# Hybrid transformer layer: gated delta rule, sliding-window attention, feed-forward and per-layer embedding

A Trainium2 kernel in Tile, and a series of changes to it. Each change is traced through the code, then its result is given.

The kernel processes 1024 prompt tokens and 64 sample tokens as columns in three chunks `CH`, with weights and activations split into high and low F32R parts so that each GEMM of `gemm_steps` sums three products in PSUM. `next_w` streams weight tiles in the order of `order`: `w_load` fetches them by DMA, and `w_split` makes `hi` and `lo` in two slots each. After `ple` and `x_norm` come beta and decay gates, keys, triangular solves and features, then sliding-window attention, the delta-rule heads, the output projection and the feed-forward blocks. During attention the generator `attend` is advanced by numbered steps, so `scores`, `spread` and `values` of successive blocks interleave with the matmuls of `gate_tile`. Results pass between phases through DRAM tiles such as `obd` and `mixd`, and Tile derives the semaphores and slot waits from the tile accesses.

## The inputs

The reference program's inputs, by name, type and shape:

~~~text
x_prompt: float32 [1, 1024, 1024]
x_sample: float32 [8, 8, 1024]
cache_conv: float32 [1, 8, 3, 3072]
state_gdn: float32 [1, 8, 8, 128, 128]
cache_swa_k: float32 [1, 8, 128, 4, 64]
cache_swa_v: float32 [1, 8, 128, 4, 64]
p_prompt: float32 [1, 1, 1024, 256]
p_sample: float32 [1, 8, 8, 256]
norm_mix: float32 [1, 1024]
w_in: float32 [1, 1024, 7696]
conv_w: float32 [1, 4, 3072]
a_log: float32 [1, 8]
dt_bias: float32 [1, 8]
gdn_norm: float32 [1, 128]
q_norm: float32 [1, 64]
k_norm: float32 [1, 64]
attn_sinks: float32 [1, 16]
w_out: float32 [1, 1024, 1024]
norm_ffn: float32 [1, 1024]
w_up: float32 [1, 1024, 4096]
w_down: float32 [1, 4096, 1024]
norm_ple: float32 [1, 1024]
w_ple_gate: float32 [1, 1024, 1024]
w_ple_proj: float32 [1, 256, 1024]
~~~

## The kernel

This version passes the check below. Parts that the changes do not touch are left out, as marked.

~~~python
from contextlib import ExitStack
import numpy as np
import concourse.bass as bass
import concourse.tile as tile
from concourse import mybir
from concourse._compat import with_exitstack
F32 = mybir.dt.float32
F32R = mybir.dt.float32r
AF = mybir.ActivationFunctionType
ALU = mybir.AluOpType
AX = mybir.AxisListType
PSUM = bass.MemoryType.PSUM
DRAM = bass.MemoryType.DRAM
P = 128
NP = 1024
NS = 64
T = NP + NS
NB = 8
KT = 8
H = 8
CH = ((0, 384), (384, 384), (768, 320))
RAWW = 3 + NP + NB * 11
CONVW = RAWW - 3
EPS = 1e-6
NEG = -1e30
NUP = 32
WIN_ORDER = list(range(8, 16)) + [40, 42, 41, 43] + list(range(32, 40)) + list(range(52, 60))
# ... lines 28 to 31 left out
def hybrid_layer(ctx: ExitStack, tc: tile.TileContext, d):
    nc = tc.nc
    act = nc.scalar.activation
    tt = nc.vector.tensor_tensor
    ts = nc.vector.tensor_scalar
    stt = nc.vector.scalar_tensor_tensor
    mm = nc.tensor.matmul
    dma = nc.sync.dma_start
    cp = ctx.enter_context(tc.tile_pool(name="cp", bufs=1))
    wp = ctx.enter_context(tc.tile_pool(name="wp", bufs=2))
    xp = ctx.enter_context(tc.tile_pool(name="xp", bufs=8))
    sm = ctx.enter_context(tc.tile_pool(name="sm", bufs=2))
    dr = ctx.enter_context(tc.tile_pool(name="dr", bufs=1, space=DRAM))
    pg = ctx.enter_context(tc.tile_pool(name="pg", bufs=3, space=PSUM))
    pn = ctx.enter_context(tc.tile_pool(name="pn", bufs=1, space=PSUM))
    pt_ = ctx.enter_context(tc.tile_pool(name="pt_", bufs=2, space=PSUM))
    pc_ = ctx.enter_context(tc.tile_pool(name="pc_", bufs=2, space=PSUM))
    def pool(stack, name, bufs=1, **kw):
        return stack.enter_context(tc.tile_pool(name=name, bufs=bufs, reuse_waits="tile", **kw))
    def psn():
        return pn.tile([P, 512], F32, name="psn", tag="psn")
    def pst():
        return pt_.tile([P, 512], F32, name="pst", tag="pst")
    def psc():
        return pc_.tile([P, 512], F32, name="psc", tag="psc")
    late = []
    def const(name, shape):
        t = cp.tile(shape, F32, name=name, tag=name)
        late.append((t, d[name]))
        return t
    cst = const("cst", [P, 5, P])
    ident, tri, half, ones, maskq = (cst[:, i] for i in range(5))
    c64 = const("c64", [NS, 200])
    tris, blks, maskqs = (c64[:, i * 64 : i * 64 + 64] for i in range(3))
# ... lines 66 to 71 left out
    vec = cp.tile([P, 32], F32, name="vec")
    late.append((vec, d["vec"].broadcast_to([P, 32])))
    alog, dtb, sinks = vec[:, 0:8], vec[:, 8:16], vec[:, 16:32]
    pwr = cp.tile([P, 64], F32, name="pwr")
    nc.vector.memset(pwr, -0.5)
    sel = cp.tile([P, 4], F32R, name="sel")
    gn05, qn8 = cp.tile([P, 1], F32, name="gn05"), cp.tile([P, 1], F32, name="qn8")
    nsink = cp.tile([P, 16], F32, name="nsink")
    def load_constants():
        for t, src in late:
            dma(t, src)
        act(sel, self32, AF.Copy)
        ts(out=gn05, in0=par[:, 24:25], scalar1=0.5, scalar2=None, op0=ALU.mult)
        ts(out=qn8, in0=par[:, 25:26], scalar1=0.125, scalar2=None, op0=ALU.mult)
        ts(out=nsink, in0=sinks, scalar1=-1.0, scalar2=None, op0=ALU.mult)
    order = [(d["wpp"][u], 1024) for u in range(2)] + [(d["wba"], 128)]
    order += [(d["win"][f], 1024) for f in WIN_ORDER]
    order += [(d["wout"][f], 1024) for f in range(KT)]
    for b in range(NUP // 4):
        order += [(d["wup"][4 * b + j], 1024) for j in range(4)] + [(d["wdn"][b, u], 1024) for u in range(4)]
    order += [(d["wpg"][f], 1024) for f in range(KT)]
    wst = dict(raw=[], split=[], used=0)
    def w_load():
        if len(wst["raw"]) < len(order):
            src, n = order[len(wst["raw"])]
            raw = wp.tile([P, 1024], F32, name="wr", tag="wr", bufs=3)
            dma(raw[:, :n], src)
            wst["raw"].append((raw, n))
    def w_split():
        i = len(wst["split"])
        if i < len(order):
            raw, n = wst["raw"][i]
            hi = wp.tile([P, 1024], F32R, name="wh", tag="wh")
            lo = wp.tile([P, 1024], F32R, name="wl", tag="wl")
            rv, hv, lv = raw[:, :n], hi[:, :n], lo[:, :n]
            if n == 128:
                rv = rv.rearrange("p (k m) -> p k m", m=16)
                both = hi[:, :256].rearrange("p (k m) -> p k m", m=32)
                hv, lv = both[:, :, 0:16], both[:, :, 16:32]
            act(hv, rv, AF.Copy)
            (nc.gpsimd if i > 1 else nc.vector).tensor_tensor(lv, rv, hv.bitcast(F32), ALU.subtract)
            wst["split"].append((hi, lo))
    def next_w():
        i = wst["used"]
        wst["used"] += 1
        while len(wst["raw"]) < min(i + 3, len(order)):
            w_load()
        while len(wst["split"]) < min(i + 2, len(order)):
            w_split()
        return wst["split"][i]
    def gemm(wcol, M, rhs, evac, inter=False):
        for _ in gemm_steps(wcol, M, rhs, evac, inter):
            pass
    side = []
    def flush():
        while side:
            side.pop(0)()
    def gemm_steps(wcol, M, rhs, evac, inter=False):
        n = len(rhs)
        def part(ps, k, c0, w):
            a, b = wcol(k)
            h, l = rhs[k]
            mm(ps[:M, :w], a, h[:, c0 : c0 + w], start=(k == 0), stop=False)
            mm(ps[:M, :w], a, l[:, c0 : c0 + w], start=False, stop=False)
            mm(ps[:M, :w], b, h[:, c0 : c0 + w], start=False, stop=(k == n - 1))
            if side:
                side.pop(0)()
        def bank():
            return pg.tile([P, 512], F32, name="ps", tag="ps")
        if inter:
            pss = [bank() for _ in CH]
            for k in range(n):
                for (c0, w), ps in zip(CH, pss):
                    part(ps, k, c0, w)
            for (c0, w), ps in zip(CH, pss):
                evac(c0, w, ps)
            return
        for c0, w in CH:
            ps = bank()
            for k in range(n):
                part(ps, k, c0, w)
            evac(c0, w, ps)
            yield
    def tile_steps(rhs, evac, M=P, inter=False):
        hi, lo = next_w()
        yield from gemm_steps(lambda k: (hi[:, k * M : k * M + M], lo[:, k * M : k * M + M]), M, rhs, evac, inter)
    def gemm_tile(rhs, evac, M=P, inter=False):
        for _ in tile_steps(rhs, evac, M, inter):
            pass
    def split_scaled(src, hi, lo, scale):
        act(hi, src, AF.Copy, scale=scale)
        stt(out=lo, in0=src, scalar=scale, in1=hi.bitcast(F32), op0=ALU.mult, op1=ALU.subtract)
    def col_rsqrt(sqs, selcols, M, mul, add, rb, np_):
        rows = rb[:M]
        def total(c0, w, hi, lo):
            ps = psc()
            mm(ps[:2, :w], selcols, hi, start=True, stop=False)
            mm(ps[:2, :w], selcols, lo, start=False, stop=True)
            act(rows[:, c0 : c0 + w], ps[:M, :w], AF.Copy)
        prev = None
        for c0, w in CH:
            sq = sqs(c0, w)
            hi = np_.tile([P, 384], F32R, name="nhi", tag="nhi", bufs=2)[:, :w]
            lo = np_.tile([P, 384], F32R, name="nlo", tag="nlo", bufs=2)[:, :w]
# ... lines 176 to 184 left out
        comp = sm.tile([P, 17], F32, name="comp", tag="comp")
# ... lines 186 to 188 left out
        dd = dr.tile([M, T], F32, name="rsd", tag=f"rsd{M}", bufs=3)
# ... lines 190 to 193 left out
    def rsqrt_pe(acc, c0, w, mul, add, rb, np_):
        n = (w + P - 1) // P
        ps = psn()
        comp = sm.tile([P, 4], F32, name="rcomp", tag="rcomp")
# ... lines 198 to 206 left out
        for c in range(n):
            m = min(P, w - c * P)
            dg = np_.tile([P, P], F32, name="dg", tag="dg", bufs=2)
# ... lines 210 to 214 left out
    def col_rsqrt_pe(acc, mul, add, rb, np_):
        for c0, w in CH:
            rsqrt_pe(acc[:, c0 : c0 + w], c0, w, mul, add, rb, np_)
    def squares(src, np_):
        def f(c0, w):
            t = np_.tile([P, 384], F32, name="nsq", tag="nsq", bufs=2)[:, :w]
            act(t, src[:, c0 : c0 + w], AF.Square)
            return t
        return f
    ppd = dr.tile([KT, P, T], F32, name="ppd")
    xs = [(xp.tile([P, T], F32R, name="xh", tag="xh"), xp.tile([P, T], F32R, name="xl", tag="xl")) for _ in range(KT)]
    with ExitStack() as st:
        pp = pool(st, "pp", 2)
        phi = pp.tile([P, 2, T], F32R, name="phi", bufs=1)
        plo = pp.tile([P, 2, T], F32R, name="plo", bufs=1)
        prhs = [(phi[:, k], plo[:, k]) for k in range(2)]
        xc = []
        for i, (c0, w) in enumerate(CH):
            raw = pp.tile([P, 2, 384], F32, name="praw", tag="praw")[:, :, :w]
# ... lines 234 to 240 left out
        for i, (c0, w) in enumerate(CH):
            t = pp.tile([P, KT, w], F32, name=f"xc{i}", bufs=1)
# ... lines 243 to 248 left out
        def x_norm(i):
            c0, w = CH[i]
            x = xc[i]
            sq = pp.tile([P, KT, 384], F32, name="xsq", tag="xsq", bufs=2)[:, :, :w]
# ... lines 253 to 260 left out
            yield
            for k in range(KT):
                hi, lo = (z[:, c0 : c0 + w] for z in xs[k])
                stt(out=x[:, k], in0=x[:, k], scalar=n_mix[:, k : k + 1], in1=rs[:, :w], op0=ALU.mult, op1=ALU.mult)
                act(hi, x[:, k], AF.Copy)
                (nc.vector if k % 4 == 0 else nc.gpsimd).tensor_tensor(lo, x[:, k], hi.bitcast(F32), ALU.subtract)
        def ple(f):
            if f % 4 == 0:
                wpl[:] = next_w()
            hi, lo = wpl
            j = f % 4
            o = pp.tile([P, T], F32, name="ppo", tag="ppo", bufs=4)
            def evac(c0, w, ps):
                act(o[:, c0 : c0 + w], ps[:, :w], AF.Copy, scale=0.5)
            gemm(lambda k: (hi[:, k * 512 + j * P : k * 512 + j * P + P], lo[:, k * 512 + j * P : k * 512 + j * P + P]),
                 P, prhs, evac)
            dma(ppd[f], o)
        wpl = [None, None]
        n0, n1, n2 = (x_norm(i) for i in range(3))
        for step in (0, 1, 2, n0, n1, n0, n0, n1, n1, 3, 4, 5, n2, n2, n2, 6, 7):
            if isinstance(step, int):
                ple(step)
            else:
                next(step, None)
    actx = ctx.enter_context(ExitStack())
    lp = pool(actx, "lp")
    cache = lp.tile([P, 24, NB, 3], F32, name="cache")
    dma(cache, d["cachec"])
    cstate = lp.tile([P, 24, 27], F32, name="cstate")
    def evac_to(dst):
        def f(c0, w, ps):
            act(dst[:, c0 : c0 + w], ps[:, :w], AF.Copy)
        return f
    def small(name, n, parts=P, **kw):
        return lp.tile([parts, n], F32, name=name, tag=name, **kw)
    gc, ngc, egl, ekd, emid, gex, nre, wsc, egls = (
        small(n, 64) for n in ("gc", "ngc", "egl", "ekd", "emid", "gex", "nre", "wsc", "egls"))
    gcs, ngcs, ekds, gexs, nres = (small(n, 8, NS) for n in ("gcs", "ngcs", "ekds", "gexs", "nres"))
    beta, betas = small("beta", 64), small("betas", 8, NS)
    xts = small("xts", H * NS, NS)
    mctx = ctx.enter_context(ExitStack())
    mp = pool(mctx, "mp")
    qs = mp.tile([64, NB, 4, 4, 8], F32, name="qs")
    ksm = mp.tile([64, 4, NS], F32, name="ksm")
    vss = mp.tile([NS, 4, 64], F32, name="vss")
    rq, rqs = mp.tile([P, 8, 2, 8], F32, name="rq"), mp.tile([P, NB], F32, name="rqs")
# ... lines 307 to 310 left out
    k1 = kctx.enter_context(ExitStack())
    kp = pool(k1, "kp", 2)
    def tmp(name, n, parts=P):
        return sv.tile([parts, n], F32, name=name, tag=name)
    ba = kp.tile([P, 9 * P], F32, name="ba", tag="ktm", bufs=1)[:32, :T]
    wb, _ = next_w()
    for c0, w in CH:
        ps = pg.tile([P, 512], F32, name="ps", tag="ps")
        for k in range(KT):
            for i in range(2):
                mm(ps[:32, :w], wb[:, k * 32 : k * 32 + 32], xs[k][i][:, c0 : c0 + w], start=(k + i == 0), stop=(k + i == KT))
        act(ba[:, c0 : c0 + w], ps[:32, :w], AF.Copy)
    ea = tmp("ea", 8)
    act(ea, alog, AF.Exp)
    def gates_tm(pt, nch, ntok, beta, sfx):
        n = H * nch
        lg = sm.tile([P, 2, 64], F32, name="lg", tag="lg")
        b, a = lg[:ntok, 0, :n], lg[:ntok, 1, :n]
        v3 = lambda z: z.rearrange("p (h c) -> p h c", c=nch)
        bc = lambda z: z[:ntok, :, None].broadcast_to([ntok, H, nch])
        part = lambda o: pt[:, :, o : o + 8].rearrange("p c h -> p h c")
        nc.vector.tensor_copy(v3(b), part(0))
        tt(v3(b), part(16), v3(b), ALU.add)
        tt(v3(a), part(8), bc(dtb), ALU.add)
        tt(v3(a), part(24), v3(a), ALU.add)
        act(beta, b, AF.Tanh, scale=0.5)
        ts(out=beta, in0=beta, scalar1=1.0, scalar2=0.5, op0=ALU.add, op1=ALU.mult)
        lg4 = sm.tile([P, 4, 64], F32, name="lg4", tag="lg4")
        e, s, s2, q = (lg4[:ntok, i, :n] for i in range(4))
        stt(out=e, in0=a, scalar=-1.0, in1=a, op0=ALU.mult, op1=ALU.min)
        act(e, e, AF.Exp)
        ts(out=s, in0=e, scalar1=2.0, scalar2=None, op0=ALU.add)
        nc.vector.reciprocal(s, s)
        tt(s, s, e, ALU.mult)
        tt(s2, s, s, ALU.mult)
        ts(out=q, in0=s2, scalar1=1.0 / 17, scalar2=None, op0=ALU.mult)
        for k in (15, 13, 11, 9, 7, 5, 3):
            stt(out=q, in0=q, scalar=1.0 / k, in1=s2, op0=ALU.add, op1=ALU.mult)
        stt(out=q, in0=q, scalar=1.0, in1=s, op0=ALU.add, op1=ALU.mult)
        ts(out=a, in0=a, scalar1=0.0, scalar2=None, op0=ALU.max)
        stt(out=a, in0=q, scalar=2.0, in1=a, op0=ALU.mult, op1=ALU.add)
        g = tmp("g" + sfx, n, ntok)
        stt(out=v3(g), in0=v3(a), scalar=-1.0, in1=bc(ea), op0=ALU.mult, op1=ALU.mult)
        return g
    pt = pst()
    for c in range(8):
        nc.tensor.transpose(pt[:, c * 32 : c * 32 + 32], ba[:, c * P : c * P + P], ident[:32, :32])
    g = gates_tm(pt[:, :256].rearrange("p (c f) -> p c f", f=32), 8, P, beta, "")
    pt = pst()
    nc.tensor.transpose(pt[:NS, :32], ba[:, NP:T], ident[:32, :32])
    gs = gates_tm(pt[:NS, :32].rearrange("p (c f) -> p c f", f=32), 1, NS, betas, "s")
# ... lines 362 to 367 left out
    act(egl, pc[:, 64:128], AF.Exp)
    tt(ekd, pc[:, 64:128], gc, ALU.subtract)
    act(ekd, ekd, AF.Exp)
    act(gex, gc, AF.Exp)
    tt(emid[0:64], pc[0:64, 128:192], gc[0:64], ALU.subtract)
    stt(out=emid[64:128], in0=pc[64:128, 128:192], scalar=-1.0, in1=gc[64:128], op0=ALU.mult, op1=ALU.add)
    act(emid, emid, AF.Exp)
    pc = pst()
    gbs = tmp("gbs", 64, NS)
    tt(gbs.rearrange("p (h b) -> p h b", b=NB), gs[:, :, None].broadcast_to([NS, H, NB]),
       bsel[:, None, :].broadcast_to([NS, H, NB]), ALU.mult)
    mm(pc[:NS, 0:8], tris, gs, start=True, stop=True)
    mm(pc[:NS, 8:16], blks, gs, start=True, stop=True)
    mm(pc[:, 16:80], ones[:NS], gbs, start=True, stop=True)
    act(gcs, pc[:NS, 0:8], AF.Copy)
    ts(out=ngcs, in0=gcs, scalar1=-1.0, scalar2=None, op0=ALU.mult)
    tt(ekds, pc[:NS, 8:16], gcs, ALU.subtract)
    act(ekds, ekds, AF.Exp)
    act(gexs, gcs, AF.Exp)
# ... lines 387 to 389 left out
    pt = pst()
    nc.tensor.transpose(pt[:64, 0:128], gc, ident)
    nc.tensor.transpose(pt[:64, 128:256], beta, ident)
    nc.tensor.transpose(pt[:8, 256:320], gcs, ident[:NS, :NS])
    nc.tensor.transpose(pt[:8, 320:384], betas, ident[:NS, :NS])
    act(gcr, pt[:64, 0:128], AF.Copy)
    act(bsol[0:64], pt[:64, 128:192], AF.Copy)
    act(bsol[64:128], pt[:64, 192:256], AF.Copy)
    gcd = dr.tile([64, P], F32, name="gcd")
# ... lines 399 to 401 left out
    gcsd = dr.tile([8, NS], F32, name="gcsd")
# ... lines 403 to 406 left out
    def conv_tile(f, cvp, dst):
        st = conv_steps(f, cvp, dst)
        while True:
            try:
                next(st)
            except StopIteration as e:
                return e.value
    def conv_steps(f, cvp, dst):
        raw = cvp.tile([P, RAWW], F32, name="raw", tag="raw", bufs=2)
# ... lines 416 to 418 left out
        def evac(c0, w, ps):
            n = min(w, NP - c0)
            act(raw[:, 3 + c0 : 3 + c0 + n], ps[:, :n], AF.Copy)
            if n < w:
                act(rs[:, :, 3:11], ps[:, n:w].rearrange("p (b t) -> p b t", t=8), AF.Copy)
# ... lines 424 to 426 left out
        c = cvp.tile([P, RAWW], F32, name="cacc", tag="cacc", bufs=2)
# ... lines 428 to 436 left out
        if dst is None:
            sg = cvp.tile([P, NS], F32, name="sg", tag="sg", bufs=2)
# ... lines 439 to 456 left out
    kTd = dr.tile([H, P, T], F32, name="kTd")
    ktd = dr.tile([H, P, 8 * P], F32, name="ktd")
    ktsd = dr.tile([H, NS, P], F32, name="ktsd")
    kkL = dr.tile([2, H, 8, 64, 64], F32, name="kkL")
    kkB = dr.tile([H, 64, 8, 64], F32, name="kkB")
    kks = sv.tile([NS, H * NS], F32, name="kks")
    LT = sv.tile([P, 64, 64], F32, name="LT")
    Ed = dr.tile([H, P, T], F32, name="Ed")
    rkt = tmp("rkt", 64)
    def key_rows(h, kT):
        dma(kTd[h], kT)
        E = kp.tile([P, T], F32, name="E", tag="E", bufs=1)
# ... lines 469 to 479 left out
        def lengths(hf, pt):
            for c in range(4):
                e = pt[:, c * P : c * P + P]
                act(e, e, AF.Square, accum_out=rk[:, hf * 4 + c : hf * 4 + c + 1])
        ktm = kp.tile([P, 9 * P], F32, name="ktm", tag="ktm", bufs=1).rearrange("p (c f) -> p c f", f=P)
# ... lines 485 to 490 left out
    def key_products(h, kT, E):
        kk = kp.tile([P, 8, P], F32, name="kk", tag="kk", bufs=1)
        kb = kp.tile([P, 8, 64], F32, name="kb", tag="kb", bufs=1)
# ... lines 494 to 512 left out
    def feature_steps():
        t = ep.tile([P, T], F32, name="tg", tag="tg")
        feat.append(t)
        yield from tile_steps(xs, evac_to(t))
    todo = []
    for h in range(H + 2):
        st = conv_steps(8 + h, kp, lambda: kp.tile([P, T], F32, name="kT", tag="kT")) if h < H else feature_steps()
# ... lines 520 to 531 left out
    xd = dr.tile([64, 64, 64], F32, name="xd")
    xtd = dr.tile([P, 64, 64], F32, name="xtd")
    xsd = dr.tile([NS, 8, 8], F32, name="xsd")
    kksd = dr.tile([NS, H, 8], F32, name="kksd")
    def prep_sample(L, rk):
# ... lines 537 to 540 left out
        br = sv.tile([P, 8], F32, name="br8", tag="br8")[:NS]
        stt(out=br, in0=rk, scalar=-1.0, in1=bl, op0=ALU.mult, op1=ALU.mult)
        dec, msk = (sv.tile([P, 64], F32, name=z, tag=z)[:NS].rearrange("p (i j) -> p i j", j=8) for z in ("dec8", "msk8"))
# ... lines 544 to 552 left out
    def substitute(L, n, np_):
        for j in range(1, n - 1):
            m = n - 1 - j
            tmp = sv.tile([P, 1024], F32, name="fs", tag="fs")[:np_, : m * j].rearrange("p (i c) -> p i c", c=j)
# ... lines 557 to 561 left out
    def solve():
# ... lines 563 to 577 left out
        L = LT.rearrange("p j i -> p i j")
        steps = substitute(L, 64, P)
        def first_inverses(r, tag):
            xi = sv.tile([P, 1024], F32, name=tag, tag=tag).rearrange("p (i j) -> p i j", j=64)
            for o in (0, 64):
                ro = r + o // 4
                act(xi[o : o + 64], L[0:64, ro : ro + 16], AF.Copy)
                dma(xd[:, ro : ro + 16], xi[o : o + 64])
# ... lines 586 to 595 left out
    def solve_sample():
        exb = sv.tile([P, 1024], F32, name="dec", tag="dec")[:NS, :512]
        kd = sv.tile([P, 64], F32, name="kd8", tag="kd8")[:NS]
# ... lines 599 to 604 left out
        ls = sv.tile([P, 64], F32, name="ls", tag="ls")[:NS]
# ... lines 606 to 610 left out
        rks = sv.tile([P, 8], F32, name="rks", tag="rks")[:NS]
# ... lines 612 to 614 left out
        xt8 = sv.tile([P, 64], F32, name="xt8", tag="xt8")[:NS].rearrange("p (j i) -> p j i", i=8)
# ... lines 616 to 619 left out
        xe = sv.tile([P, H, 8], F32, name="xe", tag="xe")[:NS]
        for h in range(H):
            dma(xe[:, h], xsd[h * 8 : h * 8 + 8].rearrange("b j i -> (b j) i"))
        rr = sv.tile([8, NS], F32, name="rr8", tag="rr8")
# ... lines 624 to 633 left out
    def advance(g, n=1):
        for _ in range(n):
            if next(g, "end") == "end":
                break
    prompt_blocks, sample_blocks = solve(), solve_sample()
    obd = dr.tile([KT, P, T], F32, name="obd")
    khd = dr.tile([4, 64, NP], F32, name="khd")
    vtd = dr.tile([2, P, 8 * P], F32, name="vtd")
    qsd = dr.tile([8, P, NP], F32, name="qsd")
    k2 = kctx.enter_context(ExitStack())
    qp = pool(k2, "qp", 2)
    def head_norm(src, w):
        rb = qp.tile([P, T], F32, name="rb", tag="rb")
        yield from col_rsqrt(squares(src, qp), sel[:, 2:4], 2, 1.0 / 64, EPS, rb, qp)
        stt(out=src, in0=src, scalar=w, in1=rb, op0=ALU.mult, op1=ALU.mult)
        yield
    def swa_k(i, kf):
        yield from head_norm(kf, kn)
        dma(d["o_kp"][i], kf[:, NP - P : NP])
        dma(d["o_ks"][i], kf[:, NP:T])
        dma(khd[2 * i : 2 * i + 2].rearrange("k d t -> (k d) t"), kf[:, :NP])
        act(ksm[:, 2 * i], kf[0:64, NP:T], AF.Copy)
        act(ksm[:, 2 * i + 1], kf[64:128, NP:T], AF.Copy)
    def swa_v(i, vf):
        yield
        vt = qp.tile([P, 9, P], F32, name="vt", tag="vt", bufs=1)
# ... lines 660 to 664 left out
    def swa_q(j):
        t = qp.tile([P, T], F32, name="qf", tag="qf", bufs=3)
        sqs = []
        def evac(c0, w, ps):
            n = min(w, NP - c0)
            act(t[:, c0 : c0 + n], ps[:, :n], AF.Copy, scale=qn8)
            sq = qp.tile([P, 384], F32, name="qsq", tag="qsq", bufs=4)
# ... lines 672 to 689 left out
    def inverse_lengths(dst, sums):
        n = int(np.prod(dst.shape[1:]))
        act(dst, sums, AF.Copy, scale=1.0 / 64)
        d2 = dst if len(dst.shape) == 2 else dst.rearrange("p e b -> p (e b)")
        nc.gpsimd.tensor_scalar(out=d2, in0=d2, scalar1=EPS, scalar2=None, op0=ALU.add)
        nc.gpsimd.tensor_tensor(d2, d2, pwr[:, :n], ALU.pow)
    def swa_qs():
        flat = qs.rearrange("p b k g t -> p (b k g t)")
        sq = qp.tile([64, NB * P], F32, name="qf", tag="qf", bufs=3)
# ... lines 699 to 706 left out
    def step_all():
        for g in list(running):
            try:
                next(g)
            except StopIteration:
                running.remove(g)
    running += [swa_k(0, feat[0]), swa_v(0, feat[1])]
    for n in range(10):
        if n < 2:
            t = qp.tile([P, T], F32, name="qf", tag="qf", bufs=3)
# ... lines 717 to 734 left out
    obs = sl.tile([P, KT, NS], F32, name="obs")
    tgs = sp.tile([P, KT, NS], F32, name="tgs", bufs=1)
    dend = dr.tile([8, 2, NP], F32, name="dend")
    def swa_keys(kv):
        raw = ep.tile([P, NP], F32, name="kraw", tag="kraw", bufs=1)
        p_ = sl if kv % 2 else sp
        hi = p_.tile([P, NP], F32R, name="khi", tag="khi", bufs=1)
        lo = p_.tile([P, NP], F32R, name="klo", tag="klo", bufs=1)
# ... lines 743 to 747 left out
    def swa_queries(j):
        qst = []
        qf = ep.tile([P, NP], F32, name="qraw", tag="qraw", bufs=1)
        dma(qf, qsd[j])
        for e in range(2):
            s = slice(e * 64, e * 64 + 64)
            o = slice(64 - e * 64, 128 - e * 64)
            q = (sl if j % 2 else sp).tile([P, NP], F32R, name="qst", tag="qst", bufs=2)
# ... lines 756 to 759 left out
    class Pair:
        def __init__(self, j):
            self.j = j
            self.qst = swa_queries(j)
            self.keys = pairs[j - 1].keys if j % 2 else swa_keys(j // 2)
            self.tab = sp.tile([P, 2, 2 * P], F32, name="tab", tag="tab")
            dma(self.tab, d["tab"][j])
    pairs, gates = [], []
    def scores(n):
        j, qb = divmod(n, 8)
        p = pairs[j]
        khi, klo = p.keys
        if qb == 0:
            p.nm = sp.tile([P, 2, 8], F32, name="nm", tag="nm")
            p.su = sp.tile([P, 2, 8], F32, name="su", tag="su")
        nk = 2 * P if qb else P
        k0 = (qb - 1) * P if qb else 0
        c0 = 2 * P - nk
        S = psc().rearrange("p (e n) -> p e n", e=2)
        for e in range(2):
            lh = p.qst[e][:, qb * P : qb * P + P]
            mm(S[:, e, c0:], lh, khi[:, k0 : k0 + nk], start=True, stop=False)
            mm(S[:, e, c0:], lh, klo[:, k0 : k0 + nk], start=False, stop=True)
        pr = sp.tile([P, 2, 2 * P], F32, name="pr", tag="pr", bufs=3)
        for e in range(2):
            stt(out=pr[:, e, c0:], in0=S[:, e, c0:], scalar=rq[:, j, e, qb : qb + 1], in1=p.tab[:, e, c0:],
                op0=ALU.mult, op1=ALU.add)
        nmq = p.nm[:, :, qb]
        nc.vector.tensor_reduce(out=nmq, in_=pr[:, :, c0:], axis=AX.X, op=ALU.max)
        stt(out=nmq, in0=nmq, scalar=-1.0, in1=nsink[:, 2 * j : 2 * j + 2], op0=ALU.mult, op1=ALU.min)
        for e in range(2):
            act(pr[:, e, c0:], pr[:, e, c0:], AF.Exp, bias=p.nm[:, e, qb : qb + 1], accum_out=p.su[:, e, qb : qb + 1])
        p.pr = p.pr + [pr] if qb else [pr]
        if qb == 4 and j < 7:
            pairs.append(Pair(j + 1))
    def spread(n):
        j, qb = divmod(n, 8)
        p = pairs[j]
        pt = pst().rearrange("p (s e n) -> p s e n", s=2, e=2)
        s0 = 0 if qb else 1
        for s in range(s0, 2):
            for e in range(2):
                nc.tensor.transpose(pt[:, s, e], p.pr[qb][:, e, s * P : s * P + P], ident)
        pT = sp.tile([P, 2, 2, P], F32, name="pTs", tag="pTs")
        act(pT[:, s0:], pt[:, s0:], AF.Copy)
        p.pT = p.pT + [pT] if qb else [pT]
        if qb == 7:
            p.es = sp.tile([P, 2, 8], F32, name="es", tag="es")
            tt(p.es, p.nm, nsink[:, 2 * j : 2 * j + 2, None].broadcast_to([P, 2, 8]), ALU.subtract)
            act(p.es, p.es, AF.Exp)
            tt(p.es, p.es, p.su, ALU.add)
            nc.vector.reciprocal(p.es, p.es)
    def values(n):
        j, qb = divmod(n, 8)
        p = pairs[j]
        if qb % 4 == 0:
            p.po = psn()
        oc = (qb % 4) * P
        c0 = (j // 2 % 2) * 64
        s0 = 0 if qb else 1
        for s in range(s0, 2):
            for e in range(2):
                mm(p.po[e * 64 : e * 64 + 64, oc : oc + P], vts[j // 4][:, qb - 1 + s, c0 : c0 + 64], p.pT[qb][:, s, e],
                   start=(s == s0), stop=(s == 1))
        tg = gates[j]
        if qb % 4 == 3:
            o = (qb - 3) * P
            stt(out=tg[:, o : o + 512], in0=tg[:, o : o + 512], scalar=1.0, in1=p.po, op0=ALU.add, op1=ALU.mult)
        if qb == 7:
            pt = pst()
            nc.tensor.transpose(pt[:16, :P], p.es.rearrange("p e q -> p (e q)"), ident)
            dn = sp.tile([16, P], F32, name="dn", tag="dn")
            act(dn, pt[:16, :P], AF.Copy)
            dma(dend[j].rearrange("e (q p) -> (e q) p", p=P), dn)
            rd = sl.tile([P, NP], F32, name="rd", tag="rd")
            for e in range(2):
                dma(rd[e * 64 : e * 64 + 64], dend[j, e : e + 1].broadcast_to([64, NP]))
            nc.gpsimd.tensor_tensor(tg[:, :NP], tg[:, :NP], rd, ALU.mult)
            dma(obd[j, :, :NP], tg[:, :NP])
    def attend():
        for n in range(64 + 2):
            if n < 64:
                scores(n)
            yield
            if 0 <= n - 1 < 64:
                spread(n - 1)
            yield
            if 0 <= n - 2 < 64:
                values(n - 2)
            yield
    def swa_sample():
        tc_, tn_ = sl.tile([P, P], F32, name="tabc", bufs=1), sl.tile([P, NB, NS], F32, name="tabn", bufs=1)
        dma(tc_, d["tabc"])
        dma(tn_, d["tabn"])
        skc = sl.tile([P, 1], F32, name="skc", bufs=1)
        nskc = sl.tile([P, 1], F32, name="nskc", bufs=1)
        dma(skc, d["sinkc"])
        ts(out=nskc, in0=skc, scalar1=-1.0, scalar2=None, op0=ALU.mult)
        for b in range(NB):
            ck = sl.tile([64, 4, P], F32, name="ck", tag="ck")
            cv = sl.tile([P, 4, 64], F32, name="cv", tag="cv")
            dma(ck, d["ck"][b])
            dma(cv, d["cv"][b])
            S = psc()
            for kv in range(4):
                o = slice(kv * 32, kv * 32 + 32)
                lh = qs[:, b, kv].rearrange("p g t -> p (g t)")
                mm(S[o, 0:P], lh, ck[:, kv], start=True, stop=True, tile_position=(0, kv * 32))
                mm(S[o, P : P + NS], lh, ksm[:, kv], start=True, stop=True, tile_position=(0, kv * 32))
            pr = sl.tile([P, P + NS], F32, name="prs", tag="prs", bufs=1)
            st = sl.tile([P, 8], F32, name="sts", tag="sts", bufs=2)
            nm, su, es = st[:, 0:1], st[:, 1:2], st[:, 2:3]
            rb_ = rqs[:, b : b + 1]
            stt(out=pr[:, :P], in0=S[:, :P], scalar=rb_, in1=tc_, op0=ALU.mult, op1=ALU.add)
            stt(out=pr[:, P:], in0=S[:, P : P + NS], scalar=rb_, in1=tn_[:, b], op0=ALU.mult, op1=ALU.add)
            nc.vector.tensor_reduce(out=nm, in_=pr, axis=AX.X, op=ALU.max)
            stt(out=nm, in0=nm, scalar=-1.0, in1=nskc, op0=ALU.mult, op1=ALU.min)
            act(pr, pr, AF.Exp, bias=nm, accum_out=su)
            act(es, skc, AF.Exp, bias=nm)
            tt(es, es, su, ALU.add)
            nc.vector.reciprocal(es, es)
            ts(out=pr, in0=pr, scalar1=es, scalar2=None, op0=ALU.mult)
            yield
            pt = pst()
            nc.tensor.transpose(pt[:, 0:P], pr[:, :P], ident)
            nc.tensor.transpose(pt[:NS, P : 2 * P], pr[:, P:], ident)
            pT = sl.tile([P, 2 * P], F32, name="pTsb", tag="pTsb", bufs=1)
            act(pT[:, :P], pt[:, :P], AF.Copy)
            act(pT[:NS, P:], pt[:NS, P : 2 * P], AF.Copy)
            yield
            po = pst()
            for kv in range(4):
                o = slice(kv * 32, kv * 32 + 32)
                mm(po[:64, o], cv[:, kv], pT[:, o], start=True, stop=False)
                mm(po[:64, o], vss[:, kv], pT[:NS, P + kv * 32 : P + kv * 32 + 32], start=False, stop=True)
            pv = po[:64, :P].rearrange("p (j e t) -> p e j t", e=2, t=8)
            for e in range(2):
                act(obs[e * 64 : e * 64 + 64, :, b * 8 : b * 8 + 8], pv[:, e], AF.Copy)
            yield
    sample = swa_sample()
    vts = [(sl if i else sp).tile([P, 8, P], F32, name="vt2", tag="vt2", bufs=1) for i in range(2)]
# ... lines 901 to 904 left out
    def gate_tile(j):
        tg = ep.tile([P, T], F32, name="tg", tag="tg")
        gates.append(tg)
        gemm_tile(xs, lambda c0, w, ps: act(tg[:, c0 : c0 + w], ps[:, :w], AF.Tanh, scale=0.5))
        nc.gpsimd.tensor_copy(tgs[:, j], tg[:, NP:T])
    for j in range(8):
        for n in range(24 * j, 24 * j + 24):
            def step(n=n):
                if n >= 8:
                    next(steps, None)
                if n >= 60 and n % 5 == 1:
                    next(sample, None)
# ... lines 917 to 922 left out
    stt(out=obs, in0=tgs, scalar=1.0, in1=obs, op0=ALU.add, op1=ALU.mult)
    dma(obd[:, :, NP:T].rearrange("j p t -> p j t"), obs)
    for b in range(NB):
        dma(d["o_ksc"][b], d["ckn"][b, 8:P])
        dma(d["o_vsc"][b], d["cvn"][b, 8:P])
# ... lines 928 to 931 left out
    mixd = dr.tile([KT, P, T], F32, name="mixd")
    def gdn_head(h, prev):
        G = lambda name, shape, bufs=1, dt=F32: gp.tile(shape, dt, name=name, tag=name, bufs=bufs)
# ... lines 935 to 944 left out
        for hf in range(2):
            o = hf * 64 + h * 8
            dma(xt[hf * 64 : hf * 64 + 64, :, hf * 64 : hf * 64 + 64], xtd[o : o + 8].rearrange("c j i -> j c i"))
        nc.gpsimd.memset(xt[64:128, :, 0:64], 0.0)
        dma(x11, xd[hs].rearrange("c i j -> i c j"))
        dma(bl, kkB[h])
# ... lines 951 to 973 left out
        ssq = gp.tile([P, 9], F32, name="ssq", tag="ssq", bufs=2)
        sso = gp.tile([P, 9], F32, name="sso", tag="sso", bufs=2)
        for hf in range(2):
            pt = psn()
            for c in range(4):
                o = (hf * 4 + c) * P
                nc.tensor.transpose(pt[:, c * P : c * P + P], q[:, o : o + P], ident)
            for c in range(4):
                e = pt[:, c * P : c * P + P]
# ... lines 983 to 1004 left out
        def evac_z(c0, w, ps):
            th = gp.tile([P, 384], F32, name="th", tag="th", bufs=2)[:, :w]
            act(th, ps[:, :w], AF.Tanh, scale=0.5)
            stt(out=gt[:, c0 : c0 + w], in0=th, scalar=1.0, in1=ps[:, :w], op0=ALU.add, op1=ALU.mult)
        def evac_ga(c0, w, ps):
            th = gp.tile([P, 384], F32, name="th", tag="th", bufs=2)[:, :w]
            act(th, ps[:, :w], AF.Tanh, scale=0.5)
            g_ = gt[:, c0 : c0 + w]
            stt(out=g_, in0=th, scalar=1.0, in1=g_, op0=ALU.add, op1=ALU.mult)
# ... lines 1014 to 1026 left out
        def out_norm(junk, w, c):
            a = sso[:w, c : c + 1]
            act(junk, ot[:w, c], AF.Square, scale=float(P**-0.5), accum_out=a)
            nc.gpsimd.tensor_tensor(a, a, ssq[:w, c : c + 1], ALU.add)
            nc.gpsimd.tensor_tensor(a, a, pwr[:w, 0:1], ALU.pow)
            nc.gpsimd.tensor_scalar(out=ot[:w, c], in0=ot[:w, c], scalar1=a, scalar2=None, op0=ALU.mult)
        def sample_steps():
# ... lines 1034 to 1040 left out
            r = gp.tile([NS, P], F32, name="rs", tag="rs")
# ... lines 1042 to 1046 left out
            vn = gp.tile([NS, P], F32, name="vns", tag="vns")
            act(vn, ps[:NS, :P], AF.Copy)
            vms = []
            for hf in range(2):
                vm = gp.tile([NS, 4, P], F32, name="vm", tag="vm")
# ... lines 1052 to 1065 left out
        def scan_steps():
            S = None
            for c in range(8):
# ... lines 1069 to 1072 left out
                else:
                    ps = psc()
                    mm(ps[:, :P], kT[:, o], S, start=True, stop=True)
                    r = gp.tile([P, P], F32, name="r", tag="r", bufs=2)
# ... lines 1077 to 1080 left out
                vn = gp.tile([P, P], F32, name="vn", tag="vn", bufs=2)
# ... lines 1082 to 1085 left out
                Sn = gp.tile([P, P], F32, name="S", tag="S", bufs=2)
# ... lines 1087 to 1099 left out
                S = Sn
# ... lines 1101 to 1111 left out
        def close():
            for hf in range(2):
                pt = pst()
                for c in range(4):
                    nc.tensor.transpose(pt[:, c * P : c * P + P], ot[:, hf * 4 + c], ident)
                g_ = gt[:, hf * 512 : hf * 512 + 512]
                stt(out=g_, in0=pt, scalar=gn05, in1=g_, op0=ALU.mult, op1=ALU.mult)
                if hf:
                    pt = pst()
                    nc.tensor.transpose(pt[:, :NS], ot[:NS, 8], ident[:NS, :NS])
                    stt(out=gt[:, NP:T], in0=pt[:, :NS], scalar=gn05, in1=gt[:, NP:T], op0=ALU.mult, op1=ALU.mult)
                    g_ = gt[:, 512:T]
                ob = G("ob", [P, 512 + NS])[:, : 512 + hf * NS]
                dma(ob, obd[h, :, hf * 512 : 512 + hf * (T - 512)])
                tt(g_, g_, ob, ALU.add)
            if h < H - 1:
                dma(mixd[h], gt)
            return gt
        return close
    def close():
        pass
# ... lines 1133 to 1135 left out
    def split_mix(m, chunks):
        hi = xp.tile([P, T], F32R, name="mh", tag="xh")
        lo = xp.tile([P, T], F32R, name="ml", tag="xl")
# ... lines 1139 to 1143 left out
    for k, tag in enumerate(("raw", "raw", "cacc", "gkT", "rg", "q", "gt")):
        m = gp.tile([P, RAWW if tag in ("raw", "cacc") else T], F32, name=tag, tag=tag, bufs=2)[:, :T]
# ... lines 1146 to 1152 left out
    def B(dt=F32, w=T):
        return tp.tile([P, w], dt, name="B", tag="B", bufs=2)
    hT = [bp.tile([P, T], F32, name=f"h{f}") for f in range(KT)]
    acc = bp.tile([P, T], F32, name="acc")
    def pair(f):
        if f < 5:
            return (bp.tile([P, T], F32R, name=f"ph{f}", tag=f"ph{f}"), bp.tile([P, T], F32R, name=f"pl{f}", tag=f"pl{f}"))
        return xp.tile([P, T], F32R, name="xh", tag="xh"), xp.tile([P, T], F32R, name="xl", tag="xl")
# ... lines 1161 to 1172 left out
        def evac(c0, w, ps):
            hc, xc_ = hT[f][:, c0 : c0 + w], xr[:, c0 : c0 + w]
            if f:
                stt(out=hc, in0=ps[:, :w], scalar=0.5, in1=xc_, op0=ALU.mult, op1=ALU.add)
            else:
                act(hc, ps[:, :w], AF.Copy, scale=0.5)
                tt(hc, hc, xc_, ALU.add)
        gemm_tile(ms, evac, inter=(f == 0))
        hs_.append(next_operand(f, n_ffn))
    rb2 = bp.tile([P, T], F32, name="rb2")
    col_rsqrt_pe(acc, 1.0 / 1024, EPS, rb2, tp)
    for blk in range(NUP // 4):
        hid = []
        for j in range(4):
            hi = xp.tile([P, T], F32R, name="uh", tag="xh")
            lo = xp.tile([P, T], F32R, name="ul", tag="xl")
            def evac(c0, w, ps):
                t = tp.tile([P, 384], F32, name="ut", tag="ut")[:, :w]
                s = tp.tile([P, 384], F32, name="us", tag="us", bufs=2)[:, :w]
# ... lines 1192 to 1204 left out
                def evac(c0, w, ps):
                    hc = hT[f][:, c0 : c0 + w]
                    tt(hc, hc, ps[:, :w], ALU.add)
# ... lines 1208 to 1212 left out
    for f in range(KT):
        pr = B()
        dma(pr, ppd[f])
        def evac(c0, w, ps):
            t = tp.tile([P, 384], F32, name="ut", tag="ut")[:, :w]
# ... lines 1218 to 1222 left out
            dma(d["o_y"][f, :, c0 : c0 + w], hc)
        gemm_tile(hs_, evac, inter=(f == 0))
def shape_constants():
    f = np.float32
    i = np.arange(P)
    cst = np.zeros((P, 5, P), f)
    cst[:, 0] = np.eye(P)
    cst[:, 1] = i[:, None] <= i[None, :]
# ... lines 1231 to 1235 left out
    le = s[:, None] <= s[None, :]
    c64 = np.zeros((NS, 200), f)
    c64[:, 0:64] = same & le
    c64[:, 64:128] = same
    c64[:, 128:192] = np.where(same & le, 0.0, NEG)
    c64[:, 192:200] = s[:, None] // 8 == np.arange(8)[None, :]
    sel = np.zeros((P, 4), f)
    sel[:, 0:2] = 1.0
    sel[:64, 2] = 1.0
    sel[64:, 3] = 1.0
    e = np.arange(8)
    msks = np.where(e[:, None] > e[None, :], 0.0, NEG).astype(f).reshape(1, -1)
    slopes = np.exp2(-8.0 * np.arange(1, 17, dtype=f) / f(16)).astype(f)
    dist = (P + i)[:, None] - np.arange(2 * P)[None, :]
    ok = (dist >= 0) & (dist <= P)
# ... lines 1251 to 1260 left out
def arrange(x_prompt, x_sample, cache_conv, state_gdn, cache_swa_k, cache_swa_v, p_prompt, p_sample, norm_mix, w_in,
            conv_w, a_log, dt_bias, gdn_norm, q_norm, k_norm, attn_sinks, w_out, norm_ffn, w_up, w_down, norm_ple,
            w_ple_gate, w_ple_proj):
    c = np.ascontiguousarray
    cols = lambda a, b: np.concatenate([a.reshape(NP, -1), b.reshape(NS, -1)], 0).T
    def wtiles(w, n):
        K, F = w.shape
        return c(w.reshape(K // P, P, F // n, n).transpose(2, 1, 0, 3)).reshape(F // n, P, (K // P) * n)
    w = w_in[0]
    wl = np.concatenate([w[:, :4096], w[:, 4112:]], 1)
    vecs = lambda v: v[0].reshape(-1, P).T
    dn = w_down[0].reshape(8, 4, P, 4, 256).transpose(0, 3, 2, 1, 4)
    par = np.concatenate([vecs(norm_mix), vecs(norm_ffn), vecs(norm_ple), gdn_norm[0][:, None],
                          np.tile(q_norm[0], 2)[:, None], np.tile(k_norm[0], 2)[:, None]], 1)
    a = dict(
        xT=c(cols(x_prompt, x_sample)).reshape(KT, P, T),
        pT=c(cols(p_prompt[0], p_sample[0])).reshape(2, P, T),
        win=wtiles(wl, P), wba=wtiles(w[:, 4096:4112], 16)[0], wout=wtiles(w_out[0], P), wup=wtiles(w_up[0], P),
        wdn=c(dn).reshape(8, 4, P, 1024), wpg=wtiles(w_ple_gate[0], P), wpp=wtiles(w_ple_proj[0], 512),
        par=c(par), cw=c(conv_w[0].reshape(4, 24, P).transpose(2, 1, 0)),
        cachec=c(cache_conv[0].reshape(NB, 3, 24, P).transpose(3, 2, 0, 1)),
        vec=c(np.concatenate([a_log[0], dt_bias[0], attn_sinks[0]])[None]),
        sinkc=c(np.repeat(attn_sinks[0], 8)[:, None]),
        s0=c(state_gdn[0].transpose(1, 2, 0, 3)),
        ck=c(cache_swa_k[0].transpose(0, 3, 2, 1)), cv=c(cache_swa_v[0]),
        ckn=c(cache_swa_k[0].reshape(NB, P, 256)), cvn=c(cache_swa_v[0].reshape(NB, P, 256)),
    )
    a.update(shape_constants())
    return a
OUTS = dict(
    o_y=(KT, P, T), o_conv=(P, 24, 27), o_gp=(H, P, P), o_gs=(H, P, NB, P), o_kp=(2, P, P), o_ks=(2, P, NS),
    o_vp=(P, 2, P), o_vs=(NS, 2, P), o_ksc=(NB, 120, 256), o_vsc=(NB, 120, 256),
)
def results(r):
# ... lines 1295 to 1299 left out
    return (
        c(y[:NP])[None], c(y[NP:]).reshape(NB, 8, 1024), c(cs[:3])[None, None], c(r["o_gp"])[None, None],
        c(r["o_kp"].reshape(256, P).T).reshape(1, 1, P, 4, 64), c(r["o_vp"]).reshape(1, 1, P, 4, 64),
        c(cs[3:]).reshape(1, NB, 3, 3072), c(r["o_gs"].transpose(2, 0, 1, 3))[None],
        np.concatenate([r["o_ksc"], ks], 1).reshape(1, NB, P, 4, 64),
        np.concatenate([r["o_vsc"], vs], 1).reshape(1, NB, P, 4, 64),
    )
def kernel(**inputs):
# ... lines 1308 to 1311 left out
    d = {k: nc.dram_tensor(k, v.shape, mybir.dt.from_np(v.dtype), kind="ExternalInput").ap() for k, v in arrays.items()}
    for k, s in OUTS.items():
        d[k] = nc.dram_tensor(k, s, F32, kind="ExternalOutput").ap()
# ... lines 1315 to 1319 left out
~~~

## The check

Each version is built for the chip and then run in the instruction-level simulator with its race detector on. The run must end, and the outputs must be finite and agree with the reference within bounds. A version can fail by a data race (a PSUM bank conflict among them), a semaphore race, a deadlock, NaN or inf, wrong values, a read of memory that it has not written, or a refusal by the build. The simulator fills memory that was never written with NaN and refuses most reads of bytes that still belong to an earlier tile. Tile gives a tile its slot at its first write; tiles of one tag take their slots in the order in which the code first writes them, while other ready work may be reordered; a deadlock over slots is found when the kernel is built.

## Change 1, to the kernel above

~~~diff
--- before.py
+++ after.py
@@ -84,7 +84,7 @@
         ts(out=gn05, in0=par[:, 24:25], scalar1=0.5, scalar2=None, op0=ALU.mult)
         ts(out=qn8, in0=par[:, 25:26], scalar1=0.125, scalar2=None, op0=ALU.mult)
         ts(out=nsink, in0=sinks, scalar1=-1.0, scalar2=None, op0=ALU.mult)
-    order = [(d["wpp"][u], 1024) for u in range(2)] + [(d["wba"], 128)]
+    order = [(d["wpp"][u], 1024) for u in range(2)] + [(d["wba"], 320)]
     order += [(d["win"][f], 1024) for f in WIN_ORDER]
     order += [(d["wout"][f], 1024) for f in range(KT)]
     for b in range(NUP // 4):
@@ -103,13 +103,8 @@
             raw, n = wst["raw"][i]
             hi = wp.tile([P, 1024], F32R, name="wh", tag="wh")
             lo = wp.tile([P, 1024], F32R, name="wl", tag="wl")
-            rv, hv, lv = raw[:, :n], hi[:, :n], lo[:, :n]
-            if n == 128:
-                rv = rv.rearrange("p (k m) -> p k m", m=16)
-                both = hi[:, :256].rearrange("p (k m) -> p k m", m=32)
-                hv, lv = both[:, :, 0:16], both[:, :, 16:32]
-            act(hv, rv, AF.Copy)
-            (nc.gpsimd if i > 1 else nc.vector).tensor_tensor(lv, rv, hv.bitcast(F32), ALU.subtract)
+            act(hi[:, :n], raw[:, :n], AF.Copy)
+            (nc.gpsimd if i> 1 else nc.vector).tensor_tensor(lo[:, :n], raw[:, :n], hi[:, :n].bitcast(F32), ALU.subtract)
             wst["split"].append((hi, lo))
     def next_w():
         i = wst["used"]
@@ -312,14 +307,8 @@
     kp = pool(k1, "kp", 2)
     def tmp(name, n, parts=P):
         return sv.tile([parts, n], F32, name=name, tag=name)
-    ba = kp.tile([P, 9 * P], F32, name="ba", tag="ktm", bufs=1)[:32, :T]
-    wb, _ = next_w()
-    for c0, w in CH:
-        ps = pg.tile([P, 512], F32, name="ps", tag="ps")
-        for k in range(KT):
-            for i in range(2):
-                mm(ps[:32, :w], wb[:, k * 32 : k * 32 + 32], xs[k][i][:, c0 : c0 + w], start=(k + i == 0), stop=(k + i == KT))
-        act(ba[:, c0 : c0 + w], ps[:32, :w], AF.Copy)
+    ba = kp.tile([P, 9 * P], F32, name="ba", tag="ktm", bufs=1)[:40, :T]
+    gemm_tile(xs, lambda c0, w, ps: act(ba[:, c0 : c0 + w], ps[:40, :w], AF.Copy), M=40)
     ea = tmp("ea", 8)
     act(ea, alog, AF.Exp)
     def gates_tm(pt, nch, ntok, beta, sfx):
@@ -328,11 +317,8 @@
         b, a = lg[:ntok, 0, :n], lg[:ntok, 1, :n]
         v3 = lambda z: z.rearrange("p (h c) -> p h c", c=nch)
         bc = lambda z: z[:ntok, :, None].broadcast_to([ntok, H, nch])
-        part = lambda o: pt[:, :, o : o + 8].rearrange("p c h -> p h c")
-        nc.vector.tensor_copy(v3(b), part(0))
-        tt(v3(b), part(16), v3(b), ALU.add)
-        tt(v3(a), part(8), bc(dtb), ALU.add)
-        tt(v3(a), part(24), v3(a), ALU.add)
+        nc.vector.tensor_copy(v3(b), pt[:, :, 0:8].rearrange("p c h -> p h c"))
+        tt(v3(a), pt[:, :, 32:40].rearrange("p c h -> p h c"), bc(dtb), ALU.add)
         act(beta, b, AF.Tanh, scale=0.5)
         ts(out=beta, in0=beta, scalar1=1.0, scalar2=0.5, op0=ALU.add, op1=ALU.mult)
         lg4 = sm.tile([P, 4, 64], F32, name="lg4", tag="lg4")
@@ -354,11 +340,11 @@
         return g
     pt = pst()
     for c in range(8):
-        nc.tensor.transpose(pt[:, c * 32 : c * 32 + 32], ba[:, c * P : c * P + P], ident[:32, :32])
-    g = gates_tm(pt[:, :256].rearrange("p (c f) -> p c f", f=32), 8, P, beta, "")
+        nc.tensor.transpose(pt[:, c * 40 : c * 40 + 40], ba[:40, c * P : c * P + P], ident[:40, :40])
+    g = gates_tm(pt[:, :320].rearrange("p (c f) -> p c f", f=40), 8, P, beta, "")
     pt = pst()
-    nc.tensor.transpose(pt[:NS, :32], ba[:, NP:T], ident[:32, :32])
-    gs = gates_tm(pt[:NS, :32].rearrange("p (c f) -> p c f", f=32), 1, NS, betas, "s")
+    nc.tensor.transpose(pt[:NS, :40], ba[:40, NP:T], ident[:40, :40])
+    gs = gates_tm(pt[:NS, :40].rearrange("p (c f) -> p c f", f=40), 1, NS, betas, "s")
     pc = pst()
     mm(pc[:, 0:64], tri, g, start=True, stop=True)
     mm(pc[:, 64:128], ones, g, start=True, stop=True)
@@ -1268,6 +1254,8 @@
         return c(w.reshape(K // P, P, F // n, n).transpose(2, 1, 0, 3)).reshape(F // n, P, (K // P) * n)
     w = w_in[0]
     wl = np.concatenate([w[:, :4096], w[:, 4112:]], 1)
+    zb = np.zeros((1024, 24), w.dtype)
+    wba = np.concatenate([w[:, 4096:4104], zb, w[:, 4104:4112]], 1)
     vecs = lambda v: v[0].reshape(-1, P).T
     dn = w_down[0].reshape(8, 4, P, 4, 256).transpose(0, 3, 2, 1, 4)
     par = np.concatenate([vecs(norm_mix), vecs(norm_ffn), vecs(norm_ple), gdn_norm[0][:, None],
@@ -1275,7 +1263,7 @@
     a = dict(
         xT=c(cols(x_prompt, x_sample)).reshape(KT, P, T),
         pT=c(cols(p_prompt[0], p_sample[0])).reshape(2, P, T),
-        win=wtiles(wl, P), wba=wtiles(w[:, 4096:4112], 16)[0], wout=wtiles(w_out[0], P), wup=wtiles(w_up[0], P),
+        win=wtiles(wl, P), wba=wtiles(wba, 40)[0], wout=wtiles(w_out[0], P), wup=wtiles(w_up[0], P),
         wdn=c(dn).reshape(8, 4, P, 1024), wpg=wtiles(w_ple_gate[0], P), wpp=wtiles(w_ple_proj[0], 512),
         par=c(par), cw=c(conv_w[0].reshape(4, 24, P).transpose(2, 1, 0)),
         cachec=c(cache_conv[0].reshape(NB, 3, 24, P).transpose(3, 2, 0, 1)),
~~~

The beta and decay gate projection moves from a packed 16-column weight tile with its own matmul loop to a zero-padded 40-column tile run through `gemm_tile` with `M=40`. Two things are to be checked: whether columns 0:8 and 32:40 of `pt` in `gates_tm` match the column order `arrange` gives `wba`, and whether `w_split` writes every column of `hi` and `lo` that `gemm_tile` reads.

`arrange` joins `w[:, 4096:4104]`, the 24 zero columns of `zb` and `w[:, 4104:4112]`, so `wba` has 40 columns with beta in 0:8 and decay in 32:40. With `M=40`, row r of `ps[:40, :w]`, and so of `ba`, is the product for column r. Each prompt transpose turns 40 rows of 128 tokens into `pt[:, c * 40 : c * 40 + 40]`, the sample one fills `pt[:NS, :40]`, and the view with `f=40` keeps that order. Eight groups take 320 columns, inside the 512 fp32 values that the Trainium skill's PSUM page gives one bank. `gates_tm` reads beta at 0:8 and decay at 32:40, which match.

`ple` takes entries 0 and 1 of `order`, so this `gemm_tile` takes entry 2, the 320-column tile that `wtiles(wba, 40)` packs as 8 groups of 40. `w_load` fills `raw[:, :n]` with n = 320, and `w_split` writes `hi[:, :n]` and `lo[:, :n]`. `tile_steps` reads `k * M : k * M + M` for k from 0 to 7, columns 0 to 319 of both tiles. Every column read is written.

Verdict: it passes the check.

Result: the version passed the check.

## Change 2, on top of change 1

~~~diff
--- before.py
+++ after.py
@@ -317,8 +317,11 @@
         b, a = lg[:ntok, 0, :n], lg[:ntok, 1, :n]
         v3 = lambda z: z.rearrange("p (h c) -> p h c", c=nch)
         bc = lambda z: z[:ntok, :, None].broadcast_to([ntok, H, nch])
-        nc.vector.tensor_copy(v3(b), pt[:, :, 0:8].rearrange("p c h -> p h c"))
-        tt(v3(a), pt[:, :, 32:40].rearrange("p c h -> p h c"), bc(dtb), ALU.add)
+        part = lambda o: pt[:, :, o : o + 8].rearrange("p c h -> p h c")
+        nc.vector.tensor_copy(v3(b), part(0))
+        tt(v3(b), part(16), v3(b), ALU.add)
+        tt(v3(a), part(8), bc(dtb), ALU.add)
+        tt(v3(a), part(24), v3(a), ALU.add)
         act(beta, b, AF.Tanh, scale=0.5)
         ts(out=beta, in0=beta, scalar1=1.0, scalar2=0.5, op0=ALU.add, op1=ALU.mult)
         lg4 = sm.tile([P, 4, 64], F32, name="lg4", tag="lg4")
~~~

`gates_tm` now forms `b` from columns 0:8 and 16:24 of each `pt` group and `a` from columns 8:16 and 24:32 plus `dtb`. Two things are to be checked: whether the columns summed into `v3(a)` hold the whole decay projection under the 40-column `wba` layout, and whether `part(16)` adds to `v3(b)` only what belongs to the beta projection.

In the version it starts from, `wba` is `w[:, 4096:4104]`, then the 24 columns of `zb`, then `w[:, 4104:4112]`. Columns 0:8 are beta, 8:32 are zero and 32:40 are decay, and the transposes carry this order into each 40-column group of `pt`. `v3(a)` is now `part(8)` plus `bc(dtb)` plus `part(24)`, that is columns 8:16 and 24:32. Both lie in the zero block: a zero weight splits into a zero `hi` and a zero `lo`, and its products are zero. No term takes 32:40, so `a` equals `dtb` for every token and the decay projection is missing.

`part(0)` copies columns 0:8 and `part(16)` adds 16:24, which are also zero, so `b` and `beta` are right. All slices end by column 32 of 40, so everything read is written and finite.

`g` is then one constant per head. `gc`, `egl`, `ekd` and `gex` are built from it, so the recurrent states and the layer output built on them come out wrong, while the sliding-window keys in `o_kp` and `o_ks` never use `g`.

Verdict: it gives wrong values.

Result: the version gave wrong values.

~~~text
output 0 (1, 1024, 1024): relative error 6.313e-02 (under 2e-2 is asked for); farthest at (0, 835, 578): -0.15221768617630005 for -1.3347361087799072
output 1 (8, 8, 1024): relative error 5.448e-02 (under 2e-2 is asked for); farthest at (7, 1, 679): -0.40387555956840515 for 0.5344370007514954
output 2 (1, 1, 3, 3072): relative error 5.918e-07 (under 2e-2 is asked for); farthest at (0, 0, 0, 319): -3.0995676517486572 for -3.099562883377075
output 3 (1, 1, 8, 128, 128): relative error 3.555e-01 (under 2e-2 is asked for); farthest at (0, 0, 7, 32, 2): 0.801180362701416 for 0.31017160415649414
output 4 (1, 1, 128, 4, 64): relative error 5.903e-07 (under 2e-2 is asked for); farthest at (0, 0, 56, 1, 13): -2.6093921661376953 for -2.6093876361846924
[cut]
~~~

## Change 3, on top of change 1

~~~diff
--- before.py
+++ after.py
@@ -823,15 +823,15 @@
             nc.gpsimd.tensor_tensor(tg[:, :NP], tg[:, :NP], rd, ALU.mult)
             dma(obd[j, :, :NP], tg[:, :NP])
     def attend():
-        for n in range(64 + 2):
+        for n in range(64 + 3):
             if n < 64:
                 scores(n)
             yield
-            if 0 <= n - 1 < 64:
-                spread(n - 1)
-            yield
             if 0 <= n - 2 < 64:
-                values(n - 2)
+                spread(n - 2)
+            yield
+            if 0 <= n - 3 < 64:
+                values(n - 3)
             yield
     def swa_sample():
         tc_, tn_ = sl.tile([P, P], F32, name="tabc", bufs=1), sl.tile([P, NB, NS], F32, name="tabn", bufs=1)
@@ -882,6 +882,11 @@
             for e in range(2):
                 act(obs[e * 64 : e * 64 + 64, :, b * 8 : b * 8 + 8], pv[:, e], AF.Copy)
             yield
+        stt(out=obs, in0=tgs, scalar=1.0, in1=obs, op0=ALU.add, op1=ALU.mult)
+        dma(obd[:, :, NP:T].rearrange("j p t -> p j t"), obs)
+        for b in range(NB):
+            dma(d["o_ksc"][b], d["ckn"][b, 8:P])
+            dma(d["o_vsc"][b], d["cvn"][b, 8:P])
     sample = swa_sample()
     vts = [(sl if i else sp).tile([P, 8, P], F32, name="vt2", tag="vt2", bufs=1) for i in range(2)]
     for i in range(2):
@@ -896,7 +901,7 @@
     for j in range(8):
         for n in range(24 * j, 24 * j + 24):
             def step(n=n):
-                if n >= 8:
+                if n >= 24:
                     next(steps, None)
                 if n >= 60 and n % 5 == 1:
                     next(sample, None)
~~~

`attend` runs `spread` and `values` one block later over 67 iterations and starts at step 24, and the sample gating and cache copies are added at the end of `swa_sample`, while those after the loop stay. Two things are to be checked: whether the `tg` and `pr` slots suffice for the longer lifetimes in the order the code writes them, and whether every `tgs[:, j]` is written before the added `stt` reads it.

`pr` has `bufs=3`. `scores(m)` writes it in iteration m, and `spread(m)` reads it in iteration m + 2, before `scores(m + 3)`, so three slots suffice. `values(m)` runs at step 24 + 3(m + 3) + 2, so the `tg` of `j` is last used at step 24j + 56. `gate_tile(j + 2)` first writes after its eighth `part`, after step 24j + 55. A shortage there can only delay that evacuation: `values(8j + 7)` needs nothing from a later `tg`, so no circle closes.

`gate_tile(j)` writes `tgs[:, j]` after its `gemm_tile` returns. That GEMM makes 3 × 8 = 24 `part` calls, each popping one `side` entry, and each `j` has 24 steps. `swa_sample` has 8 × 3 = 24 yields, so its tail runs at the 25th `next(sample, None)`. Those fall at n = 61, 66 and so on; the 25th is n = 181.

Step 181 belongs to `j` = 7, steps 168 to 191, and runs at the 14th `part`. The added `stt` therefore reads all of `tgs` before `tgs[:, 7]` is written. No write of `tgs` has claimed those bytes, and the simulator refuses most reads of what still belongs to an earlier tile, this `stt` among them; a chip would gate with stale data. The gating left after the loop would also gate `obs` a second time, but this read comes first.

Verdict: it reads memory that it has not written, or goes out of bounds.

Result: the version read memory that it had not written, or went out of bounds.

~~~text
RuntimeError: Attempt to read data for sbuf tensor tgs_3738 (id: 377) accessed memory that's potentially conflicting with
  - qf_3383 (line 652, id: 354)
  - qf_3703 (line 684, id: 375)
~~~

## Change 4, to the kernel above

~~~diff
--- before.py
+++ after.py
@@ -103,13 +103,8 @@
             raw, n = wst["raw"][i]
             hi = wp.tile([P, 1024], F32R, name="wh", tag="wh")
             lo = wp.tile([P, 1024], F32R, name="wl", tag="wl")
-            rv, hv, lv = raw[:, :n], hi[:, :n], lo[:, :n]
-            if n == 128:
-                rv = rv.rearrange("p (k m) -> p k m", m=16)
-                both = hi[:, :256].rearrange("p (k m) -> p k m", m=32)
-                hv, lv = both[:, :, 0:16], both[:, :, 16:32]
-            act(hv, rv, AF.Copy)
-            (nc.gpsimd if i > 1 else nc.vector).tensor_tensor(lv, rv, hv.bitcast(F32), ALU.subtract)
+            act(hi[:, :n], raw[:, :n], AF.Copy)
+            (nc.gpsimd if i> 1 else nc.vector).tensor_tensor(lo[:, :n], raw[:, :n], hi[:, :n].bitcast(F32), ALU.subtract)
             wst["split"].append((hi, lo))
     def next_w():
         i = wst["used"]
~~~

`w_split` now splits every weight tile into contiguous `hi` and `lo` columns, without the interleaved layout for the 128-column tile. Two things are to be checked: whether every column of `wb` that the `ba` matmuls read in 32-column groups is written, and whether the rows of `ba` that `gates_tm` reads through `part` hold the high and low products it adds.

`order` gives `wba` as 128 columns: 8 groups of 16, one per `k`. `w_split` now writes `hi[:, :n]` with n = 128, so columns 0 to 127 of that `wh` tile. The `ba` loop takes `wb[:, k * 32 : k * 32 + 32]` for k from 0 to 7, columns 0 to 255. From k = 4 the stationary operand starts at column 128, and columns 128 to 255 have no writer in this tile. Tag `wh` has the two slots of `wp`, and entry 2 takes the slot of entry 0, a 1024-column `wpp` tile that filled those bytes. The matmul at k = 4 reads bytes that still belong to that earlier tile, and the read is refused. A chip would multiply by stale weights.

`wb, _ = next_w()` drops `lo`, and `part(16)` and `part(24)` expect low products in rows 16:32 of `ba`. For k below 4, those rows come from the high weights of group 2k + 1 multiplied by `xs[k]`. This second fault gives wrong gates, but it needs the finished accumulation, and the read at k = 4 comes first.

Verdict: it reads memory that it has not written, or goes out of bounds.

Result: the version read memory that it had not written, or went out of bounds.

~~~text
RuntimeError: Attempt to read data for sbuf tensor wh_360 (id: 63) accessed memory that's potentially conflicting with
  - wh_121 (line 104, id: 37)
~~~

## Change 5, on top of change 1

~~~diff
--- before.py
+++ after.py
@@ -823,7 +823,7 @@
             nc.gpsimd.tensor_tensor(tg[:, :NP], tg[:, :NP], rd, ALU.mult)
             dma(obd[j, :, :NP], tg[:, :NP])
     def attend():
-        for n in range(64 + 2):
+        for n in range(64 + 3):
             if n < 64:
                 scores(n)
             yield
@@ -896,7 +896,7 @@
     for j in range(8):
         for n in range(24 * j, 24 * j + 24):
             def step(n=n):
-                if n >= 8:
+                if n >= 24:
                     next(steps, None)
                 if n >= 60 and n % 5 == 1:
                     next(sample, None)
@@ -906,11 +906,6 @@
     for _ in steps:
         pass
     advance(sample, 100)
-    stt(out=obs, in0=tgs, scalar=1.0, in1=obs, op0=ALU.add, op1=ALU.mult)
-    dma(obd[:, :, NP:T].rearrange("j p t -> p j t"), obs)
-    for b in range(NB):
-        dma(d["o_ksc"][b], d["ckn"][b, 8:P])
-        dma(d["o_vsc"][b], d["cvn"][b, 8:P])
     sctx.close()
     ectx.close()
     mctx.close()
~~~

`attend` gets one more iteration and starts at step 24, and the sample gating of `obs`, its store to `obd` and the `o_ksc` and `o_vsc` copies after the loop are removed. Two things are to be checked: whether each `tg` slot is released before a later `gate_tile` needs it, and whether `obd[:, :, NP:T]`, `o_ksc` and `o_vsc` are still written.

`values(m)` is the third section of iteration m + 2, so with the start at 24 it runs at step 24 + 3(m + 2) + 2 = 3m + 32. The last use of the `tg` of `j` is in `values(8j + 7)`, step 24j + 53. `gate_tile(j + 2)` first writes its `tg` after eight `part` calls, after step 24j + 55. Two `tg` tiles are live at once, no more than the two that `feature_steps` keeps in `feat` from the same tag. The added iteration n = 66 fails all three guards and issues nothing.

`values` stores `obd[j, :, :NP]` at `qb == 7`. `swa_sample` leaves its result in `obs`, and the line that carried `obs` into `obd[:, :, NP:T]` is removed. `close` in `gdn_head` loads `obd[h, :, hf * 512 : 512 + hf * (T - 512)]`. For `hf` = 1 this is columns 512 to 1087, of which the last 64 of 576 on each of 128 partitions still hold the NaN fill.

The removed copies to `o_ksc` and `o_vsc` leave two outputs unfilled as well. Those are compared after the run, while the load from `obd` happens during it.

Verdict: it produces NaN or inf.

Result: the version produced NaN or inf.

~~~text
NonfiniteError: obd_2258 has 8192 nan elements, 11.11111111111111%
~~~

## Change 6, on top of change 1

~~~diff
--- before.py
+++ after.py
@@ -827,11 +827,11 @@
             if n < 64:
                 scores(n)
             yield
-            if 0 <= n - 1 < 64:
-                spread(n - 1)
-            yield
             if 0 <= n - 2 < 64:
-                values(n - 2)
+                spread(n - 2)
+            yield
+            if 0 <= n - 3 < 64:
+                values(n - 3)
             yield
     def swa_sample():
         tc_, tn_ = sl.tile([P, P], F32, name="tabc", bufs=1), sl.tile([P, NB, NS], F32, name="tabn", bufs=1)
@@ -896,7 +896,7 @@
     for j in range(8):
         for n in range(24 * j, 24 * j + 24):
             def step(n=n):
-                if n >= 8:
+                if n >= 24:
                     next(steps, None)
                 if n >= 60 and n % 5 == 1:
                     next(sample, None)
~~~

`attend` runs `spread` two blocks and `values` three blocks behind `scores`, keeps its 66 iterations, and starts at step 24. Two things are to be checked: whether `values` is reached for every block that `scores` handles, so that all of `obd[j, :, :NP]` is written, and whether the `tg` and `pr` slots suffice for the longer lifetimes in the order the code writes them.

`range(64 + 2)` gives n from 0 to 65. `scores(n)` covers blocks 0 to 63, and `spread(n - 2)` covers 0 to 63. `values(n - 3)` runs for n from 3 to 65, blocks 0 to 62; block 63 would need n = 66. Block 63 is `j` = 7, `qb` = 7. The store `dma(obd[j, :, :NP], tg[:, :NP])` stands under `if qb == 7:`, so it is issued for `j` 0 to 6 and never for 7.

`pr` has three slots. `scores(m)` writes it in iteration m and `spread(m)` reads it in iteration m + 2, before `scores(m + 3)`, so three suffice. The `tg` of `j` is last used at step 24j + 56, just after `gate_tile(j + 2)` wants its first write at 24j + 55. That write can wait, since `values(8j + 7)` needs no later `tg`. The slots hold.

In `close`, head 7 with `hf` = 0 loads `obd[h, :, hf * 512 : 512 + hf * (T - 512)]`, columns 0 to 511 on 128 partitions. All of them belong to the missing store, so the whole load is NaN fill.

Verdict: it produces NaN or inf.

Result: the version produced NaN or inf.

~~~text
NonfiniteError: obd_2258 has 65536 nan elements, 100%
~~~
